# A change to a kernel

A Trainium2 kernel in Tile. Each change is traced through the code before it is run; then its result is given, and at the end why.

## The inputs

From the reference program:

~~~python
D_MODEL = 1024
BATCH = 1
SEQ = 256
DEPTH = 2
HEAD_DIM = 64
ROPE_THETA = 10000.0
NEG_INF = -1e30
BIG_SCORE = 1e30
LN_EPS = 1e-5
Q_BLOCK = 128
A_HEADS = 4
A_VDIM = 2 * HEAD_DIM
B_HEADS = 8
B_KV_HEADS = 2
IDX_HEADS = 4
IDX_DIM = 64
DSA_TOPK = 256
DSA_Q_CHUNK = 64
C_HEADS = 8
MOBA_BLOCK = 256
MOBA_TOPK = 3
MOBA_Q_CHUNK = 16
D_HEADS = 8
D_KV_HEADS = 2
NSA_CMP_LEN = 32
NSA_CMP_STRIDE = 16
NSA_SLC_BLOCK = 64
NSA_SLC_TOPK = 16
NSA_WINDOW = 512
NSA_PHI_HIDDEN = 256
NSA_Q_CHUNK = 32
F_DENSE = 2816
N_EXPERTS = 8
TOP_K = 2
F_EXPERT = 3584
MOE_BLOCK = 256
DN_ALPHA = (2 * DEPTH) ** 0.25
DN_BETA = (8 * DEPTH) ** -0.25
N_EVEN = (DEPTH + 1) // 2
N_ODD = DEPTH // 2
A_QK = A_HEADS * 2 * HEAD_DIM
A_V = A_HEADS * A_VDIM
B_Q = B_HEADS * HEAD_DIM
B_KV = B_KV_HEADS * HEAD_DIM
I_Q = IDX_HEADS * IDX_DIM
EVEN_SIZES = (A_QK, A_QK, A_V, B_Q, B_KV, B_KV, I_Q, IDX_DIM, IDX_HEADS)
P_EVEN = sum(EVEN_SIZES)
D_MIX_EVEN = A_V + B_Q
C_QKV = C_HEADS * HEAD_DIM
def setup_inputs(seed: int = 0) -> dict:
    key = jax.random.key(seed)
    keys = iter(jax.random.split(key, 32))
    def nrm(shape, scale):
        return jax.random.normal(next(keys), shape, F32) * scale
    d = D_MODEL
    return {
        'x': nrm((BATCH, SEQ, d), 1.0),
        'ev_w_in': nrm((N_EVEN, d, P_EVEN), d ** -0.5),
        'ev_w_out': nrm((N_EVEN, D_MIX_EVEN, d), D_MIX_EVEN ** -0.5 * DN_BETA),
        'dif_lambda': nrm((N_EVEN, 4, HEAD_DIM), 0.1),
        'dif_subln': 1.0 + nrm((N_EVEN, A_VDIM), 0.05),
        'ffd_w_gate': nrm((N_EVEN, d, F_DENSE), d ** -0.5),
        'ffd_w_up': nrm((N_EVEN, d, F_DENSE), d ** -0.5),
        'ffd_w_down': nrm((N_EVEN, F_DENSE, d), F_DENSE ** -0.5 * DN_BETA),
        'od_w_in': nrm((N_ODD, d, P_ODD), d ** -0.5),
        'od_w_out': nrm((N_ODD, D_MIX_ODD, d), D_MIX_ODD ** -0.5 * DN_BETA),
        'nsa_gate_b': nrm((N_ODD, D_HEADS * 3), 0.01),
        'nsa_pe': nrm((N_ODD, 2, NSA_CMP_LEN, HEAD_DIM), 0.1),
        'nsa_phi_w1': nrm((N_ODD, 2, NSA_CMP_LEN * HEAD_DIM, NSA_PHI_HIDDEN), (NSA_CMP_LEN * HEAD_DIM) ** -0.5),
        'nsa_phi_w2': nrm((N_ODD, 2, NSA_PHI_HIDDEN, HEAD_DIM), NSA_PHI_HIDDEN ** -0.5),
        'moe_w_router': nrm((N_ODD, d, N_EXPERTS), d ** -0.5),
        'moe_b_router': nrm((N_ODD, N_EXPERTS), 0.01),
        'moe_w_gate': nrm((N_ODD, N_EXPERTS, d, F_EXPERT), d ** -0.5),
        'moe_w_up': nrm((N_ODD, N_EXPERTS, d, F_EXPERT), d ** -0.5),
        'moe_w_down': nrm((N_ODD, N_EXPERTS, F_EXPERT, d), F_EXPERT ** -0.5 * DN_BETA),
        'ln_mix_g': 1.0 + nrm((DEPTH, d), 0.05),
        'ln_mix_b': nrm((DEPTH, d), 0.02),
        'ln_ffn_g': 1.0 + nrm((DEPTH, d), 0.05),
        'ln_ffn_b': nrm((DEPTH, d), 0.02),
    }
def setup_inputs(seed=0):
    import zlib
    import numpy as np
    out = dict(_drawn_inputs(seed))
    spreads = {}
    factors = {'dif_lambda': 8.0,
     'dif_subln': 4.201,
     'nsa_gate_b': 64.0,
     'nsa_pe': 6.195,
     'moe_b_router': 21.673}
    for name, (base, spread) in spreads.items():
        noise = np.random.default_rng([zlib.crc32(name.encode()), seed]).standard_normal(out[name].shape)
        drawn = base * np.exp(spread * noise) if base else spread * noise
        out[name] = jnp.asarray(drawn.astype(out[name].dtype))
    for name, factor in factors.items():
        out[name] = (out[name] * factor).astype(out[name].dtype)
    return out
~~~

## The kernel

This version passes the check below. Parts that the changes do not touch are left out, as marked.

~~~python
import math
from contextlib import ExitStack, contextmanager, nullcontext
import concourse.bass as bass
import concourse.tile as tile
from concourse import mybir
from concourse._compat import with_exitstack
F32 = mybir.dt.float32
F32R = mybir.dt.float32r
BF16 = mybir.dt.bfloat16
U32 = mybir.dt.uint32
I32 = mybir.dt.int32
AF = mybir.ActivationFunctionType
ALU = mybir.AluOpType
AX = mybir.AxisListType
P = 128
S = 256
D = 1024
NT = 2
KD = D // P
NEG = -1e30
GONE = -3e38
F_DENSE = 2816
NE = 8
F_EXP = 3584
EPS = 1e-5
ALPHA = 4 ** 0.25
LAM_INIT = 0.8 - 0.6 * math.exp(0.0)
TOPK = 64
NCMP = 15
# ... lines 30 to 36 stand in the diff
                  moe_w_router, moe_b_router, moe_w_gate, moe_w_up, moe_w_down,
                  ln_mix_g, ln_mix_b, ln_ffn_g, ln_ffn_b, rope_tab, out):
    nc = tc.nc
    PSUM = bass.MemoryType.PSUM
    def mkpool(name, bufs=1, side="left", **kw):
        return tc.tile_pool(name=name, bufs=bufs, side=side, reuse_waits="tile", **kw)
    const = ctx.enter_context(mkpool("const"))
    wraw = ctx.enter_context(mkpool("wraw", NRAW))
    act = ctx.enter_context(mkpool("act"))
    wsplit = ctx.enter_context(mkpool("wsplit", NSPLIT))
    fctx = ctx.enter_context(ExitStack())
    split_pools = [wsplit] * NSPLIT
    nsplit = [0]
    NEXTRA = 2 * (8 - NSPLIT)
    @contextmanager
    def more_raw(name, n, first=0):
        with mkpool(name, n) as pool:
            raw_pools.append((pool, n))
            nraw[0] = first
            yield
            raw_pools.pop()
            nraw[0] = 0
    @contextmanager
    def more_split(name, side="left", first=0):
        with mkpool(name, 8 - NSPLIT, side) as pool:
            split_pools.extend([pool] * (8 - NSPLIT))
            nsplit[0] = first
            yield
            del split_pools[NSPLIT:]
            nsplit[0] = 0
    lnp = fctx.enter_context(mkpool("lnp"))
    fr = fctx.enter_context(mkpool("fr"))
    raw_pools = [(wraw, NRAW)]
    nraw = [0]
    xt = act.tile([P, NT, D], F32, tag="res", name="x0", bufs=2)
    rt = const.tile([P, NT, 5, 32], F32, name="rt")
    colrow = const.tile([P, P], F32, name="colrow")
    nc.gpsimd.iota(colrow, pattern=[[1, P]], base=0, channel_multiplier=-1, allow_small_or_imprecise_dtypes=True)
    ident = const.tile([P, P], F32, name="ident")
    nc.vector.tensor_scalar(ident, colrow, 0.0, None, op0=ALU.is_equal)
    identb = const.tile([P, P], BF16, name="identb")
    nc.vector.tensor_copy(identb, ident)
    causalb = const.tile([P, P], BF16, name="causalb")
    nc.vector.tensor_scalar(causalb, colrow, 0.0, NEG, op0=ALU.is_gt, op1=ALU.mult)
    loads = []
    def raw_tile():
        n = nraw[0] % sum(b for _, b in raw_pools)
        nraw[0] += 1
        for pool, b in raw_pools:
            if n < b:
                return pool.tile([P, 1024], F32, tag="raw", name="raw")
            n -= b
    def load_raw(src, kt, n):
        raws = []
        step = max(1, min(kt, 1024 // n))
        for k0 in range(0, kt, step):
            kk = min(step, kt - k0)
            raw = raw_tile()
            rv = raw[:, :kk * n]
            ld = nc.sync.dma_start(rv.rearrange("p (k n) -> p k n", n=n),
                                   src[k0 * P:(k0 + kk) * P, :].rearrange("(k p) n -> p k n", p=P))
            loads.append(ld.ins)
            raws.append((rv, kk, n))
        return raws
    def behind(ins):
        return tc.issue_after(ins) if ins is not None else nullcontext()
    def split_w(raws, after=()):
        ps_ = []
        for i, (rv, kk, n) in enumerate(raws):
            w = kk * n
            pool = split_pools[nsplit[0] % len(split_pools)]
            nsplit[0] += 1
            wh = pool.tile([P, 1024], F32R, tag="wh", name="wh")
            wl = pool.tile([P, 1024], F32R, tag="wl", name="wl")
            nc.scalar.copy(wh[:, :w], rv)
            with behind(after[i] if i < len(after) else None):
                nc.vector.tensor_tensor(wl[:, :w], rv, wh[:, :w].bitcast(F32), ALU.subtract)
            for k in range(0, w, n):
                ps_.append((wh[:, k:k + n], wl[:, k:k + n]))
        return ps_
    def load_w(src, kt, n, after=()):
        return split_w(load_raw(src, kt, n), after)
    def mm3(ps, pairs, first=True, last=True):
        n = len(pairs)
        for i, ((ah, al), (wh, wl)) in enumerate(pairs):
            nc.tensor.matmul(ps, ah, wh, start=first and i == 0, stop=False)
            nc.tensor.matmul(ps, ah, wl, start=False, stop=False)
            nc.tensor.matmul(ps, al, wh, start=False, stop=last and i == n - 1)
    lowed = []
    def split_psum(hi, lo, ps, scale=None):
        if scale is None:
            nc.scalar.copy(hi, ps)
            lowed.append(nc.vector.tensor_tensor(lo, ps, hi.bitcast(F32), ALU.subtract).ins)
# ... lines 130 to 132 left out
    def transposed(pool, tag, src, hi, lo, n):
        for i0 in range(0, n, 4):
            m = min(4, n - i0)
            ps = pool.tile([P, 4, P], F32, tag=tag, name="tps")
            for i in range(m):
                nc.tensor.transpose(ps[:, i], src[:, (i0 + i) * P:(i0 + i + 1) * P], ident)
            split_psum(hi[:, i0:i0 + m], lo[:, i0:i0 + m], ps[:, :m])
    def parts_tiles():
        return [(fr.tile([P, KD, P], F32R, tag="xTh", name="xTh", bufs=3),
                 fr.tile([P, KD, P], F32R, tag="xTl", name="xTl", bufs=3)) for _ in range(NT)]
    def parts(tiles, k):
        return tiles[0][:, k], tiles[1][:, k]
    def x_parts(src):
        ts = (fr.tile([P, KD, P], F32R, tag="xTh", name="xTh", bufs=3),
              fr.tile([P, KD, P], F32R, tag="xTl", name="xTl", bufs=3))
        transposed(at, "sp", src, ts[0], ts[1], KD)
        return [parts(ts, k) for k in range(KD)]
    def rsqrt(pool, v, scale, eps, w):
# ... lines 151 to 153 left out
        nc.vector.tensor_scalar(m, v, -0.5 * scale, -0.5 * eps, op0=ALU.mult, op1=ALU.add)
        nc.vector.tensor_scalar(q.bitcast(I32), m.bitcast(I32), 1, 2, op0=ALU.logical_shift_left,
                                op1=ALU.logical_shift_right)
        nc.vector.tensor_scalar(y.bitcast(I32), q.bitcast(I32), -1.0, float(0x5f3759df - 0x00400000),
                                op0=ALU.mult, op1=ALU.add)
        for _ in range(3):
            if w == 1:
                nc.vector.tensor_scalar(q, y, y, m, op0=ALU.mult, op1=ALU.mult)
                nc.vector.tensor_scalar(y, q, 1.5, y, op0=ALU.add, op1=ALU.mult)
            else:
                nc.vector.tensor_tensor(q, y, y, ALU.mult)
                nc.vector.tensor_tensor(q, q, m, ALU.mult)
                nc.vector.scalar_tensor_tensor(y, q, 1.5, y, op0=ALU.add, op1=ALU.mult)
        return y
    def ln_rows(l, i, q=nc.gpsimd, alloc=None):
        g, b = [alloc() if alloc else lnp.tile([P, D], F32, tag=n, name=n) for n in ("lng", "lnb")]
        gv, bv_ = ((ln_mix_g, ln_mix_b), (ln_ffn_g, ln_ffn_b))[i]
        q.dma_start(g, gv[l:l + 1, :].to_broadcast([P, D]))
        q.dma_start(b, bv_[l:l + 1, :].to_broadcast([P, D]))
# ... lines 173 to 181 left out
    def normalize(z, mu, r, g, b, y):
        cs = [slice(h * 512, (h + 1) * 512) for h in range(2)]
        for c in cs:
            nc.vector.scalar_tensor_tensor(y[:, c], z[:, c], mu, g[:, c], op0=ALU.subtract, op1=ALU.mult)
        for c in cs:
            last = nc.vector.scalar_tensor_tensor(y[:, c], y[:, c], r, b[:, c], op0=ALU.mult, op1=ALU.add)
        normed.append(last.ins)
    def layer_norm(z, g, b, y=None):
        mu, r = layer_stats(z)
        normalize(z, mu, r, g, b, z if y is None else y)
# ... lines 192 to 195 left out
    def bank(shape=(P, 512), name="bk"):
        return at.tile(list(shape), F32, tag="sp" if name in TAGS else "at", name=name)
    def mbank(name, tag="mm"):
        return mm.tile([P, 512], F32, tag=tag, name=name)
    def out_weights(wo):
        ws = []
        for c in range(2):
            cs = slice(c * 512, (c + 1) * 512)
            raws = load_raw(wo[0:512, cs], 4, 512)
            for k0 in range(0, 4, 2):
                raw = raw_tile()
                for g_ in range(2):
                    nc.sync.dma_start(
                        raw[g_ * 64:g_ * 64 + 64].rearrange("p (r n) -> p r n", n=512),
                        wo[512 + g_ * 256 + k0 * 64:640 + g_ * 256 + k0 * 64, cs].rearrange("(r d) n -> d r n", d=64))
                raws.append((raw, 2, 512))
            ws.append(split_w(raws))
        return ws
    def mixer_out(ws, mp_, res, y, t, order, z=None):
        z = y[:, t] if z is None else z
        ps = [mbank("mops", "mo") for _ in range(2)]
        for i in order:
            for c in range(2):
                mm3(ps[c], [(parts(mp_[t], k), ws[c][k]) for k in range(4 * i, 4 * i + 4)],
                    first=i == order[0], last=i == order[1])
        for c in range(2):
            cs = slice(c * 512, (c + 1) * 512)
            nc.vector.scalar_tensor_tensor(z[:, cs], res[:, t, cs], ALPHA, ps[c], op0=ALU.mult, op1=ALU.add)
        return layer_norm(z, *gb, y[:, t])
    def project(xp, src, n, consume, raws=None, after=()):
        w = split_w(raws or load_raw(src, KD, n), after)
        for t in range(NT):
            ps = mbank("mmps")
            mm3(ps[:, :n], list(zip(xp[t], w)))
            consume(t, ps)
    def rope(pool, ps, nh, t, dst, scaled=False, gqa=False):
        cos = rt[:, t, 3 if scaled else 0]
        sin = rt[:, t, 4 if scaled else 1]
# ... lines 234 to 241 left out
        for j, op in ((0, ALU.subtract), (1, ALU.add)):
# ... lines 243 to 249 left out
    def evac(dst, src):
        flip[0] ^= 1
        if flip[0]:
            nc.scalar.copy(dst, src)
        else:
            nc.vector.tensor_copy(dst, src)
    def to_heads(dst, srcs, t):
        ps = bank((P, 4, P), "hps")
        for i, s in enumerate(srcs):
            nc.tensor.transpose(ps[:, i], s, ident)
        evac(dst[:, :, t * P:(t + 1) * P], ps[:, :len(srcs)])
    def to_blocks(dst, srcs, t):
        ps = bank((P, 4, P), "hps")
        for i, s in enumerate(srcs):
            nc.tensor.transpose(ps[:, i], s, ident)
        for half in range(2):
            r = slice(half * 64, half * 64 + 64)
            evac(dst[r, :, half, t * P:(t + 1) * P], ps[r, :len(srcs)])
    def blocks_tile(pool, n, name):
        b = pool.tile([P, n, 2, S], F32, name=name)
# ... lines 270 to 274 left out
    def softmax8(pool, qT, kb_, kslot, qt, maskb, sums):
        nk = (qt + 1) * P
        ns = 512 // (2 * nk)
        nm = pool.tile([P, 8], F32, tag="nm", name="nm", bufs=3)
        e = [pool.tile([P, 4, S], F32, tag="e", name="e", bufs=NE_) for _ in range(2)]
        mk = maskb.shape[-1]
        for s0 in range(0, 4, ns):
# ... lines 282 to 287 left out
            nc.vector.tensor_reduce(nm[:, 2 * s0:2 * (s0 + ns)], ps, axis=AX.X, op=ALU.max, negate=True)
            for j in range(2 * ns):
                i = 2 * s0 + j
                nc.scalar.activation(e[i // 4][:, i % 4, :nk], ps[:, j], AF.Exp, bias=nm[:, i:i + 1],
# ... lines 292 to 297 left out
    def pv_T(pool, oT, e, qt, vsl, shared, first=True, last=True):
        for kb in range(qt + 1):
            for half in range(2):
                ps = bank((P, 4, P), "ptps")
                for s_ in range(4):
                    nc.tensor.transpose(ps[:, s_], e[s_ // 2][:, s_ % 2 * 2 + half, kb * P:(kb + 1) * P], ident)
                pT = pool.tile([P, 4, P], F32, tag="pT", name="pT", bufs=3)
                evac(pT, ps)
                o = oT[half * 64:half * 64 + 64]
                end = last and kb == qt
                if shared:
                    nc.tensor.matmul(o, vsl(half, kb), pT, start=first and kb == 0, stop=end, skip_group_check=True)
                else:
                    for s_ in range(4):
                        nc.tensor.matmul(o[:, s_], vsl(2 * s_ + half, kb), pT[:, s_],
                                         start=first and kb == 0 and s_ == 0, stop=end, skip_group_check=True)
    def weighted(pool, q, kb_, kslot, qt, maskb, gate_=None):
# ... lines 315 to 318 left out
        if gate_ is not None:
# ... lines 320 to 323 left out
    wr = const.tile([P, KD, NE], F32, name="wr")
    br = const.tile([P, NE], F32, name="br")
    w0 = ev_w_in[0]
    raws = []
    for t in range(NT):
        nc.sync.dma_start(xt[:, t], x[0, t * P:(t + 1) * P, :])
        raws += load_raw(w0[t * 512:(t + 1) * 512, 2048:2560], 4, 512)
    nc.sync.dma_start(rt, rope_tab.rearrange("(t p) c f -> p t c f", p=P))
# ... lines 332 to 339 left out
    iqT = ap.tile([P, 2, S], F32, name="iqT")
    ikB = blocks_tile(ap, 1, "ikB")
    iw = ap.tile([P, NT, 4], F32, name="iw")
    bqT = ap.tile([P, 4, S], F32, name="bqT")
    aqT = ap.tile([P, 4, S], F32, name="aqT")
# ... lines 345 to 347 left out
    def c_b(t, ps):
# ... lines 349 to 351 left out
        nc.scalar.copy(bv[:, t], ps[:, 128:256])
# ... lines 353 to 361 left out
        def f(t, ps):
            r = roped()
            rope(ap, ps, 8, t, r, scaled, gqa)
            to(dst, pairs_of(r), t)
        return f
    project(xp, None, 512, c_b, raws)
# ... lines 368 to 386 left out
        for _ in range(TOPK // 8):
# ... lines 388 to 436 left out
        ps = bank((P, 4, P), "dtps")
# ... lines 438 to 478 left out
    with more_split("splitf", "right", NSPLIT), mkpool("ffn") as fp, more_raw("rawf", NEXTRA):
        g, b = gb
        KF = F_DENSE // P
        x1p.append(x_parts(x1[:, 1]))
        hT = [(fp.tile([P, KF, P], F32R, name=f"hTh{t}"), fp.tile([P, KF, P], F32R, name=f"hTl{t}"))
              for t in range(NT)]
        for c0 in range(0, F_DENSE, 512):
            n = min(512, F_DENSE - c0)
            ln0, ln1 = normed[-2:]
            wg = load_w(ffd_w_gate[0][:, c0:c0 + n], KD, n, (None, None, None, ln0) if c0 == 0 else ())
            wu = load_w(ffd_w_up[0][:, c0:c0 + n], KD, n, (ln0, ln0, ln1, ln1) if c0 == 0 else ())
            for t in range(NT):
                pg = mbank("pg")
                mm3(pg[:, :n], list(zip(x1p[t], wg)))
                pu = mbank("pu", "mo")
# ... lines 494 to 497 left out
                k0 = c0 // P
# ... lines 499 to 504 left out
        for k0, t in steps:
            if k0 not in wds:
                wds[k0] = load_w(ffd_w_down[0][k0 * P:(k0 + 2) * P, :], 2, D)
            for c in range(2):
                cs = slice(c * 512, (c + 1) * 512)
                mm3(pd[t][c], [((hT[t][0][:, k0 + i], hT[t][1][:, k0 + i]), (wds[k0][i][0][:, cs], wds[k0][i][1][:, cs]))
                               for i in range(2)], first=k0 == 0, last=k0 + 2 == KF)
            if k0 + 2 == KF:
                for c in range(2):
                    cs = slice(c * 512, (c + 1) * 512)
# ... lines 515 to 548 left out
    def c_dq(t, ps):
        raw = roped()
# ... lines 551 to 562 left out
    def c_w(t, ps):
        nc.scalar.copy(vsw[:, t, 1], ps[:, 128:256])
# ... lines 565 to 568 left out
        nc.vector.tensor_tensor(g, ps[:, 256:280], gateb, ALU.add)
        nc.vector.tensor_scalar(g, g, -80.0, None, op0=ALU.max)
        nc.scalar.activation(g, g, AF.Exp, scale=-1.0)
        nc.vector.tensor_scalar(g, g, 1.0, None, op0=ALU.add)
        nc.vector.reciprocal(g, g)
    selm = ap.tile([P, NT, 64], F32, name="selm")
    with tc.issue_after(turned):
        for a in range(NT):
            nc.vector.tensor_copy(selm[:, a], ident[:, a::2])
        pet = bank((P, 32), "pet")
        nc.tensor.transpose(pet, pe32, ident[:32, :32])
# ... lines 580 to 589 left out
        for q in range(4):
            r = slice(q * 32, q * 32 + 32)
            nc.vector.tensor_tensor(fold[r], ident[r, q * 32:q * 32 + 30],
                                    ident[r, q * 32 + 30:q * 32 + 31].to_broadcast([32, 30]), ALU.add)
    def compress():
# ... lines 595 to 603 left out
        nc.scalar.copy(km, kp)
# ... lines 605 to 613 left out
        hp = bank((P, 2, S), "hp")
        for z in range(2):
            for q in range(4):
                raw = raw_tile()
                rv = raw.rearrange("p (k n) -> p k n", n=S)
# ... lines 619 to 622 left out
        hs = ap.tile([P, 2, S], F32, tag="rope_u", name="cmp_hs", bufs=2)
        nc.vector.tensor_copy(hs, hp)
        ht = bank((P, 4, 32), "ht")
        for m in range(4):
            nc.tensor.matmul(ht[:, m, :30], hs[:, m // 2, m % 2 * P:(m % 2 + 1) * P], fold, start=True, stop=True)
# ... lines 628 to 631 left out
        nc.vector.tensor_scalar(u, u, 0.044715, 1.0, op0=ALU.mult, op1=ALU.add)
# ... lines 633 to 635 left out
        nc.vector.tensor_scalar(u, u, 1.0, None, op0=ALU.add)
# ... lines 637 to 660 left out
    nc.gpsimd.iota(cval, pattern=[[P, NT], [-16, NCMP]], base=-31, channel_multiplier=1,
# ... lines 662 to 667 left out
    def compressed():
# ... lines 669 to 675 left out
        for qt in range(NT):
            nc.vector.tensor_tensor(ec[:, qt, :, :, :NCMP], cps[:, qt, :, :, :NCMP],
                                    cneg[:, qt, None, None, :].to_broadcast([P, 2, 4, NCMP]), ALU.add)
# ... lines 679 to 683 left out
        nc.vector.tensor_reduce(mx, ev, axis=AX.X, op=ALU.add)
# ... lines 685 to 690 left out
    def nsa_start(qt):
        oT = mbank("oT", "mo").rearrange("p (s q) -> p s q", q=P)
        for i, kb_ in ((0, ksB), (1, kwB)):
            e = weighted(lp, drT, kb_, lambda s: 0, qt, causalb, gates(qt, 1 + i))
            pv_T(lp, oT, e, qt, gv(i), True, first=i == 0, last=False)
        return oT
    def nsa_end(qt, oT):
        pcT = bank((P, 2, P), "pcT")
        for g in range(2):
            nc.tensor.transpose(pcT[:, g], ec[:, qt, g].rearrange("p a n -> p (a n)"), ident)
        pc = ap.tile([P, 2, P], F32, tag="pc", name="pc", bufs=1)
        evac(pc, pcT)
# ... lines 703 to 712 left out
    x3 = act.tile([P, NT, D], F32, tag="res", name="x3", bufs=2)
    iota8 = act.tile([P, NE], F32, name="iota8")
    nc.gpsimd.iota(iota8, pattern=[[1, NE]], base=0, channel_multiplier=0, allow_small_or_imprecise_dtypes=True)
    assign = act.tile([P, NT, NE], BF16, name="assign")
    weight = act.tile([P, NT, NE], F32, name="weight")
    posm = act.tile([P, NT, NE], F32, name="posm")
    before = act.tile([P, P], BF16, name="before")
    nc.vector.tensor_scalar(before, colrow, 0.0, None, op0=ALU.is_gt)
    ones = act.tile([P, P], BF16, name="ones")
    nc.vector.memset(ones, 1.0)
    gwr = act.tile([P, KD, NE], F32, name="gwr")
    s1 = act.tile([P, NE], F32, name="s1")
    s0 = act.tile([P, NE], F32, name="s0")
    def router_weights():
        ps = bank((P, 2, NE), "rsps")
        for i, row in enumerate(gb):
            for k0 in range(0, KD, 4):
                pt = bank((P, 4, P), "rtps")
                for k in range(4):
                    nc.tensor.transpose(pt[:, k], row[:, (k0 + k) * P:(k0 + k + 1) * P], ident)
                rT = lp.tile([P, 4, P], F32, tag="pT", name="rowT", bufs=3)
                evac(rT, pt)
                for k in range(4):
                    nc.tensor.matmul(ps[:, i], rT[:, k], wr[:, k0 + k], start=k0 + k == 0, stop=k0 + k == KD - 1)
                if i == 0:
                    nc.vector.tensor_tensor(gwr[:, k0:k0 + 4], wr[:, k0:k0 + 4], rT[:, :, :NE], ALU.mult)
        nc.vector.tensor_copy(s1, ps[:, 0])
        nc.vector.tensor_tensor(s0, ps[:, 1], br, ALU.add)
    zcopy, weighed = [], []
    def router(t, z, mu, r, xT):
        for i0 in range(0, KD, 4):
            ps = rbank((P, 4, P), "x3ps")
            for i in range(4):
                nc.tensor.transpose(ps[:, i], z[:, (i0 + i) * P:(i0 + i + 1) * P], ident)
            zcopy.append(nc.scalar.copy(xT[:, i0:i0 + 4], ps).ins)
        lg = rbank((P, NE), "lg")
        for k in range(KD):
            nc.tensor.matmul(lg, xT[:, k], gwr[:, k], start=k == 0, stop=k == KD - 1)
        L = act.tile([P, NE], F32, tag="L", name="L", bufs=2)
        mr = act.tile([P, 1], F32, tag="ln_mr", name="ln_mr", bufs=2)
        nc.vector.scalar_tensor_tensor(mr, mu, -1.0, r, op0=ALU.mult, op1=ALU.mult)
        nc.vector.scalar_tensor_tensor(L, s1, mr, s0, op0=ALU.mult, op1=ALU.add)
        nc.vector.scalar_tensor_tensor(L, lg, r, L, op0=ALU.mult, op1=ALU.add)
        m8 = act.tile([P, 8], F32, tag="rm8", name="rm8", bufs=2)
        i8 = act.tile([P, 8], U32, tag="ri8", name="ri8", bufs=2)
        nc.vector.max(m8, L)
        nc.vector.max_index(i8, m8, L)
        idx = act.tile([P, 2], F32, tag="ridx", name="ridx", bufs=2)
        nc.vector.tensor_copy(idx, i8[:, 0:2])
        o1 = act.tile([P, 2, NE], F32, tag="ro", name="ro", bufs=2)
        nc.vector.tensor_tensor(o1, iota8[:, None, :].to_broadcast([P, 2, NE]),
                                idx[:, :, None].to_broadcast([P, 2, NE]), ALU.is_equal)
        nc.vector.tensor_tensor(assign[:, t], o1[:, 0], o1[:, 1], ALU.add)
        cnt = rbank((P, 2, NE), "cnt")
        for i in range(t + 1):
            nc.tensor.matmul(cnt[:, 0], before if i == t else ones, assign[:, i], start=i == 0, stop=i == t)
        nc.vector.scalar_tensor_tensor(posm[:, t], assign[:, t], -4096.0, cnt[:, 0], op0=ALU.mult, op1=ALU.add)
# ... lines 770 to 772 left out
        nc.vector.tensor_scalar(w[:, 0:1], w[:, 1:2], 1.0, None, op0=ALU.add)
# ... lines 774 to 776 left out
        weighed.append(nc.vector.scalar_tensor_tensor(weight[:, t], o1[:, 1], w[:, 1:2], weight[:, t],
                                                      op0=ALU.mult, op1=ALU.add).ins)
# ... lines 779 to 789 left out
    project(xp, w1[:, 1024:1536], 512, lambda t, ps: nc.scalar.copy(cv[:, t], ps))
# ... lines 791 to 794 left out
    zs = [fr.tile([P, D], F32, tag=tag, name="z", bufs=3) for tag in ("xTh", "xTl")]
# ... lines 796 to 800 left out
    router(0, zs[0], *mu_r, lp.tile([P, KD, P], F32, tag="e", name="zT", bufs=NE_))
# ... lines 802 to 804 left out
    for i in range(NRAW2):
# ... lines 806 to 808 left out
    gu = ctx.enter_context(mkpool("gu", 4, space=PSUM))
    yp = ctx.enter_context(mkpool("yp", 2, space=PSUM))
    tr = ctx.enter_context(mkpool("tr", 2, space=PSUM))
    mp = ctx.enter_context(mkpool("moe"))
    def trb(shape, name):
        return tr.tile(list(shape), F32, tag="tr", name=name)
    rbank = trb
    iota = mp.tile([P, P], F32, name="iota")
    nc.gpsimd.iota(iota, pattern=[[1, P]], base=0, channel_multiplier=0, allow_small_or_imprecise_dtypes=True)
    xh = act.tile([P, NT, D], F32R, tag="res", name="x3h", bufs=2)
    xl = mp.tile([P, NT, D], F32R, name="x3l")
    total = router(1, zs[1], *mu_r, mp.tile([P, KD, P], F32, tag="xeh", name="zT", bufs=3))
    for t in range(NT):
        with tc.issue_after(zcopy[-1]):
            nc.scalar.copy(xh[:, t], x3[:, t])
    lows = []
    def x3_low(ins):
        with tc.issue_after(ins):
            for t in range(NT):
                lows.append(nc.vector.tensor_tensor(xl[:, t], x3[:, t], xh[:, t].bitcast(F32), ALU.subtract).ins)
    for t in range(NT):
        nc.tensor.matmul(total, ones, assign[:, t], start=t == 0, stop=t == NT - 1)
    most = mp.tile([P, 1], F32, name="most")
    nc.vector.tensor_reduce(most, total, axis=AX.X, op=ALU.max)
    NS = NE - 1
    key = mp.tile([P, NE], F32, name="key")
    nc.vector.scalar_tensor_tensor(key, total, 8.0, iota8, op0=ALU.mult, op1=ALU.add)
    onehot = mp.tile([P, NS, NS], F32, name="onehot")
    rank = mp.tile([P, NS], F32, name="rank")
    nc.vector.tensor_tensor(onehot, key[:, None, 1:].to_broadcast([P, NS, NS]),
                            key[:, 1:, None].to_broadcast([P, NS, NS]), ALU.is_gt)
    nc.vector.tensor_reduce(rank, onehot, axis=AX.X, op=ALU.add)
    nc.vector.tensor_tensor(onehot, rank[:, None, :].to_broadcast([P, NS, NS]),
                            iota8[:, 0:NS, None].to_broadcast([P, NS, NS]), ALU.is_equal)
    def by_rank(name, src, n):
        tmp = mp.tile([P, NT, NS, NS], F32, tag="bytmp", name="bytmp", bufs=1)
        dst = mp.tile([P, n, NS], F32, name=name)
        nc.vector.tensor_tensor(tmp[:, :n], src[:, :, None, :].to_broadcast([P, n, NS, NS]),
                                onehot[:, None].to_broadcast([P, n, NS, NS]), ALU.mult)
        nc.vector.tensor_reduce(dst, tmp[:, :n], axis=AX.X, op=ALU.add)
        return dst
    posr = by_rank("posr", posm[:, :, 1:], NT)
    weightr = by_rank("weightr", weight[:, :, 1:], NT)
    idxr = by_rank("idxr", iota8[:, None, 1:], 1)
    keyr = by_rank("keyr", key[:, None, 1:], 1)
    idxi = mp.tile([P, NS], I32, name="idxi")
    nc.vector.tensor_copy(idxi, idxr[:, 0])
    SMALL = 64
    nc.vector.tensor_scalar(keyr[:, 0, 4:5], keyr[:, 0, 4:5], 0.125, float(P - SMALL), op0=ALU.mult, op1=ALU.add)
    nc.vector.tensor_tensor(most, most, keyr[:, 0, 4:5], ALU.max)
# ... lines 859 to 872 stand in the diff
                                               op0=ALU.add, op1=ALU.is_equal)
        if then:
            then(last.ins)
        xe = []
        for src, nm in ((xh, "xeh"), (xl, "xel")):
            dst = [mp.tile([P, KD, P], F32R, tag=nm, name=nm, bufs=3) for _ in range(n)]
            for k0 in range(0, KD, 2):
                ps = trb((P, 2, n, P), "xeps")
                for k in range(2):
                    for t in range(NT):
                        nc.tensor.matmul(ps[:, k], src[:, t, (k0 + k) * P:(k0 + k + 1) * P], d[:, t, :n],
                                         start=t == 0, stop=t == NT - 1)
                for i in range(n):
                    (nc.scalar.copy if then and src is xh else evac)(dst[i][:, k0:k0 + 2], ps[:, :, i])
            xe.append(dst)
        ps = trb((P, 4, P), "dps")
        for i in range(n):
            for t in range(NT):
                nc.tensor.transpose(ps[:, 2 * i + t], d[:, t, i].bitcast(F32), ident)
        gp = trb((P, 2), "gp")
        for i, r in enumerate(rs):
            for t in range(NT):
                nc.tensor.matmul(gp[:, i:i + 1], d[:, t, i].bitcast(F32), columns(r)[1][:, t],
                                 start=t == 0, stop=t == NT - 1)
        gs = mp.tile([P, 2], F32, tag="gs", name="gs", bufs=2)
        nc.vector.tensor_copy(gs[:, :n], gp[:, :n])
        res = {}
        for i, r in enumerate(rs):
            dT = mp.tile([P, NT, P], F32R, tag="dT", name="dT", bufs=3)
            evac(dT, ps[:, 2 * i:2 * i + 2])
# ... lines 903 to 914 stand in the diff
                for t in range(NT):
                    for j, src in enumerate((xh, xl)):
                        nc.tensor.matmul(ps[:, k], src[:, t, (k0 + k) * P:(k0 + k + 1) * P], d[:, t, 0:SMALL],
                                         start=t == 0 and j == 0, stop=t == NT - 1 and j == 1)
            evac(xs[:, k0:k0 + 4], ps)
# ... lines 920 to 986 stand in the diff
        nc.scalar.activation(yh, y, AF.Copy, scale=gs)
        nc.vector.scalar_tensor_tensor(yl, y, gs, yh.bitcast(F32), op0=ALU.mult, op1=ALU.subtract)
        return yh, yl
    def combine(ys, gs, dT, first):
        for c in range(2):
            cs = slice(c * 512, (c + 1) * 512)
            rows = slice(0, P)
            if len(ys) == 2:
                yh, yl = split_y(ys[c], gs)
            else:
                rows = slice(c * SMALL, (c + 1) * SMALL)
                if c == 0:
                    yh, yl = split_y(ys[0], gs)
            for t in range(NT):
                ps = trb((P, 512), "cps")
                nc.tensor.matmul(ps, dT[rows, t], yh[rows], start=True, stop=False)
                nc.tensor.matmul(ps, dT[rows, t], yl[rows], start=False, stop=True)
                if first:
                    nc.vector.scalar_tensor_tensor(acc[:, t, cs], x3[:, t, cs], ALPHA, ps, op0=ALU.mult, op1=ALU.add)
# ... lines 1006 to 1034 stand in the diff
    beyond = nc.values_load(mosti[0:1, 0:1], min_val=0, max_val=S)
    with tc.If(beyond > P):
        experts(True)
    g, b = ln_rows(1, 1, nc.sync, raw_tile)
    for t in (1, 0):
        z = acc[:, t]
        mu, r = layer_stats(z)
        cs = [slice(h * 512, (h + 1) * 512) for h in range(2)]
        if t == 0:
            normalize(z, mu, r, g, b, z)
        else:
            mr = act.tile([P, 1], F32, tag="ln_mr", name="ln_mr", bufs=2)
            nc.vector.scalar_tensor_tensor(mr, mu, -1.0, r, op0=ALU.mult, op1=ALU.mult)
            for c, eng in zip(cs, (nc.gpsimd, nc.vector)):
                nc.scalar.activation(z[:, c], z[:, c], AF.Identity, bias=mr, scale=r)
                eng.tensor_tensor(z[:, c], z[:, c], g[:, c], ALU.mult)
                eng.tensor_tensor(z[:, c], z[:, c], b[:, c], ALU.add)
        for c in cs:
# ... lines 1053 to 1057 left out
_OUTS = [((1, S, D), 'float32')]
def _rope_table():
    import numpy as np
    inv = np.float32(10000.0) ** (-np.arange(0, 64, 2, dtype=np.float32) / np.float32(64))
    ang = np.arange(S, dtype=np.float32)[:, None] * inv[None, :].astype(np.float32)
# ... lines 1063 to 1065 left out
def kernel(**inputs):
# ... lines 1067 to 1073 left out
    for name in _INS + ['rope_table']:
        a = _rope_table() if name == 'rope_table' else _np.ascontiguousarray(inputs[name])
        arrays[f"in_{name}_dram"] = a
        args.append(nc.dram_tensor(f"in_{name}_dram", a.shape, _mybir.dt.from_np(a.dtype), kind="ExternalInput").ap())
    for i, (shape, dtype) in enumerate(_OUTS):
        dt = _mybir.dt.from_np(_np.dtype(dtype))
        args.append(nc.dram_tensor(f"out_{i}_dram", shape, dt, kind="ExternalOutput").ap())
# ... lines 1081 to 1084 left out
~~~

## The check

Each version is built for the chip and then run in the instruction-level simulator with its race detector on. The run must end, and the outputs must be finite and agree with the reference within bounds. A version can fail by a data race, a semaphore race, a deadlock, NaN or inf, wrong values, a read of memory that it has not written, or a refusal by the build. The simulator fills memory that was never written with NaN and refuses most reads of bytes that still belong to an earlier tile. Tile gives a tile its slot at its first write; tiles of one tag take their slots in the order in which the code first writes them, while other ready work may be reordered; a deadlock over slots is found when the kernel is built.

## Change 1, to the kernel above

~~~diff
--- before.py
+++ after.py
@@ -30,7 +30,7 @@
 TPG = 1
 NRAW = 4
 NSPLIT = 5
-NRAW2 = 20
+NRAW2 = 19
 @with_exitstack
 def hybrid_kernel(ctx, tc, x, ev_w_in, ev_w_out, dif_lambda, dif_subln, ffd_w_gate, ffd_w_up, ffd_w_down,
                   od_w_in, od_w_out, nsa_gate_b, nsa_pe, nsa_phi_w1, nsa_phi_w2,
@@ -859,14 +859,13 @@
     mosti = mp.tile([P, 1], I32, name="mosti")
     nc.vector.tensor_scalar(mosti, most, 0.49, None, op0=ALU.add)
     acc = x3
-    ORDER = (None, 4, 0, 1, 5, 2, 3, 6)
-    def small(r):
-        return r is not None and r >= 4
+    LARGE, FEW = (None, 0, 1, 2, 3), (4, 5, 6)
+    PATTERN = "LLSLSLLS" * 4
     def columns(r):
         return (posm[:, :, 0:1], weight[:, :, 0:1]) if r is None else (posr[:, :, r:r + 1], weightr[:, :, r:r + 1])
     def dispatch(rs, base, then=None):
         n = len(rs)
-        d = mp.tile([P, NT, 2, P], F32R, tag="d", name="d", bufs=1)
+        d = mp.tile([P, NT, 2, P], F32R, tag="h", name="d", bufs=2)
         for t in range(NT):
             for i, r in enumerate(rs):
                 last = nc.vector.tensor_scalar(d[:, t, i], iota, float(base(r) - 4096), columns(r)[0][:, t],
@@ -903,12 +902,12 @@
             res[r] = ([(xe[0][i][:, k], xe[1][i][:, k]) for k in range(KD)], gs[:, i:i + 1], dT)
         return res
     def dispatch_small(r):
-        d = mp.tile([P, NT, P], F32R, tag="d", name="d_s", bufs=1)
+        d = mp.tile([P, NT, P], F32R, tag="h", name="d_s", bufs=2)
         for t in range(NT):
             for h in range(2):
                 nc.vector.tensor_scalar(d[:, t, h * SMALL:(h + 1) * SMALL], iota[:, 0:SMALL], -4096.0,
                                         columns(r)[0][:, t], op0=ALU.add, op1=ALU.is_equal)
-        xs = mp.tile([P, KD, SMALL], F32, tag="xeh", name="xs", bufs=3)
+        xs = mp.tile([P, KD, SMALL], F32, tag="xs", name="xs", bufs=1)
         for k0 in range(0, KD, 4):
             ps = trb((P, 4, SMALL), "xeps")
             for k in range(4):
@@ -920,67 +919,102 @@
         gp = trb((P, 1), "gp")
         for t in range(NT):
             nc.tensor.matmul(gp, d[:, t].bitcast(F32), columns(r)[1][:, t], start=t == 0, stop=t == NT - 1)
-        gs = mp.tile([P, 2], F32, tag="gs", name="gs", bufs=2)
+        gs = mp.tile([P, 2], F32, tag="gs_s", name="gs_s", bufs=1)
         nc.vector.tensor_copy(gs[:, 0:1], gp)
         ps = trb((P, NT, P), "dps")
         for t in range(NT):
             nc.tensor.transpose(ps[:, t], d[:, t].bitcast(F32), ident)
-        dT = mp.tile([P, NT, P], F32R, tag="dT", name="dT", bufs=3)
+        dT = mp.tile([P, NT, P], F32R, tag="dT_s", name="dT_s", bufs=1)
         evac(dT, ps)
         return {r: (xs, gs[:, 0:1], dT)}
-    NC = F_EXP // 512
+    CHUNKS = [(c, min(1024, F_EXP - c)) for c in range(0, F_EXP, 1024)]
     def weights_of(e):
         ws = (moe_w_gate, moe_w_up, moe_w_down)
         if isinstance(e, int):
             return [w[0, e] for w in ws]
         return [w[0, bass.ds(e, 1)].rearrange("o d f -> (o d) f") for w in ws]
-    def gate_up(ws, c, xe, after=((), ())):
-        cs = slice(c * 512, (c + 1) * 512)
-        wg = load_w(ws[0][:, cs], KD, 512, after[0])
-        wu = load_w(ws[1][:, cs], KD, 512, after[1])
-        pg = gu.tile([P, 512], F32, tag="gu", name="pg")
-        mm3(pg, list(zip(xe, wg)))
-        pu = gu.tile([P, 512], F32, tag="gu", name="pu")
-        mm3(pu, list(zip(xe, wu)))
-        h = mp.tile([P, 512], F32, tag="h", name="h", bufs=2)
-        nc.scalar.activation(h, pg, AF.Silu)
-        nc.vector.tensor_tensor(h, h, pu, ALU.mult)
-        return h
+    def halves(w, n):
+        return [w[:, j:j + 512] for j in range(0, n, 512)]
     def whole(raws):
         return [rv[:, k:k + n] for rv, kk, n in raws for k in range(0, kk * n, n)]
-    def gate_up_small(ws, c, xs):
-        cs = slice(c * 512, (c + 1) * 512)
-        wg = whole(load_raw(ws[0][:, cs], KD, 512))
-        wu = whole(load_raw(ws[1][:, cs], KD, 512))
-        ps = gu.tile([P, 512], F32, tag="gu", name="pgu")
-        for k in range(KD):
-            for i, w in enumerate((wg, wu)):
-                nc.tensor.matmul(ps[i * SMALL:(i + 1) * SMALL], xs[:, k], w[k], start=k == 0, stop=k == KD - 1)
-        h = mp.tile([P, 512], F32, tag="h", name="h_s", bufs=2)
-        nc.scalar.activation(h[:SMALL], ps[:SMALL], AF.Silu)
-        nc.vector.tensor_tensor(h[:SMALL], h[:SMALL], ps[SMALL:], ALU.mult)
-        return h
-    def down(ws, c, h, ys):
-        wd = load_w(ws[2][c * 512:(c + 1) * 512, :], 4, D)
-        hh = mp.tile([P, 4, P], F32R, tag="hTh", name="hTh", bufs=2)
-        hl = mp.tile([P, 4, P], F32R, tag="hTl", name="hTl", bufs=2)
-        transposed(*((gu, "gu") if TPG else (tr, "tr")), h, hh, hl, 4)
-        for k in range(4):
-            for n in range(2):
-                cs = slice(n * 512, (n + 1) * 512)
-                mm3(ys[n], [((hh[:, k], hl[:, k]), (wd[k][0][:, cs], wd[k][1][:, cs]))],
-                    first=c == 0 and k == 0, last=c == NC - 1 and k == 3)
-    def down_small(ws, c, h, ys):
-        wd = whole(load_raw(ws[2][c * 512:(c + 1) * 512, :], 4, D))
-        ps = gu.tile([P, 4, SMALL], F32, tag="gu", name="tps")
-        for k in range(4):
-            nc.tensor.transpose(ps[:, k], h[:SMALL, k * P:(k + 1) * P], ident[:SMALL, :SMALL])
-        hT = mp.tile([P, 4, SMALL], F32, tag="hTh", name="hT_s", bufs=2)
-        evac(hT, ps)
-        for k in range(4):
-            for n in range(2):
-                nc.tensor.matmul(ys[0][n * SMALL:(n + 1) * SMALL], hT[:, k], wd[k][:, n * 512:(n + 1) * 512],
-                                 start=c == 0 and k == 0, stop=c == NC - 1 and k == 3)
+    def hbuf(name):
+        return mp.tile([P, 512], F32, tag="h", name=name, bufs=2)
+    def gate_up(ws, c0, n, xe, mid, after=()):
+        raws = [load_raw(w[:, c0:c0 + n], KD, n) for w in ws[:2]]
+        banks = []
+        for i, nm in enumerate(("pg", "pu")):
+            ps = [gu.tile([P, 512], F32, tag="gu", name=nm) for _ in range(n // 512)]
+            k = 0
+            for m, raw in enumerate(raws[i]):
+                for wh, wl in split_w([raw], after[m:m + 1] if i == 0 else ()):
+                    for p_, h_, l_ in zip(ps, halves(wh, n), halves(wl, n)):
+                        mm3(p_, [(xe[k], (h_, l_))], first=k == 0, last=k == KD - 1)
+                    k += 1
+                    if i == 0 and k == 2:
+                        mid()
+            banks.append(ps)
+        hs = []
+        for pg in banks[0]:
+            hs.append(hbuf("h"))
+            nc.scalar.activation(hs[-1], pg, AF.Silu)
+        for h, pu in zip(hs, banks[1]):
+            nc.vector.tensor_tensor(h, h, pu, ALU.mult)
+        return hs
+    def gate_up_small(ws, c0, n, xs, mid):
+        step = max(1, 1024 // n)
+        ps = [gu.tile([P, 512], F32, tag="gu", name="pgu") for _ in range(n // 512)]
+        for k0 in range(0, KD, step):
+            rows = slice(k0 * P, (k0 + step) * P)
+            wg, wu = [whole(load_raw(w[rows, c0:c0 + n], step, n)) for w in ws[:2]]
+            for k in range(step):
+                for j, p_ in enumerate(ps):
+                    for i, w in enumerate((wg, wu)):
+                        nc.tensor.matmul(p_[i * SMALL:(i + 1) * SMALL], xs[:, k0 + k], halves(w[k], n)[j],
+                                         start=k0 + k == 0, stop=k0 + k == KD - 1)
+                if k0 + k == 1:
+                    mid()
+        hs = []
+        for p_ in ps:
+            h = hbuf("h_s")
+            nc.scalar.activation(h[:SMALL], p_[:SMALL], AF.Silu)
+            nc.vector.tensor_tensor(h[:SMALL], h[:SMALL], p_[SMALL:], ALU.mult)
+            hs.append(h)
+        return hs
+    def turn(hs):
+        ts = []
+        for h in hs:
+            hh = mp.tile([P, 4, P], F32R, tag="hTh", name="hTh", bufs=2)
+            hl = mp.tile([P, 4, P], F32R, tag="hTl", name="hTl", bufs=2)
+            transposed(tr, "tr", h, hh, hl, 4)
+            ts += [(hh[:, k], hl[:, k]) for k in range(4)]
+        return ts
+    def turn_small(hs):
+        ts = []
+        for h in hs:
+            ps = trb((P, 4, SMALL), "tps")
+            for k in range(4):
+                nc.tensor.transpose(ps[:, k], h[:SMALL, k * P:(k + 1) * P], ident[:SMALL, :SMALL])
+            hT = mp.tile([P, 4, SMALL], F32, tag="hTh", name="hT_s", bufs=2)
+            evac(hT, ps)
+            ts += [hT[:, k] for k in range(4)]
+        return ts
+    def down(ws, c0, n, ts, ys):
+        raws = load_raw(ws[2][c0:c0 + n, :], n // P, D)
+        for k, raw in enumerate(raws):
+            (wh, wl), = split_w([raw])
+            for y, h_, l_ in zip(ys, halves(wh, D), halves(wl, D)):
+                mm3(y, [(ts[k], (h_, l_))], first=c0 == 0 and k == 0, last=c0 + n == F_EXP and k == n // P - 1)
+    def down_small(ws, c0, n, ts, y):
+        wd = whole(load_raw(ws[2][c0:c0 + n, :], n // P, D))
+        ps = gu.tile([P, 512], F32, tag="gu", name="pds")
+        for k, w in enumerate(wd):
+            for i in range(2):
+                nc.tensor.matmul(ps[i * SMALL:(i + 1) * SMALL], ts[k], w[:, i * 512:(i + 1) * 512],
+                                 start=k == 0, stop=k == n // P - 1)
+        if c0 == 0:
+            nc.scalar.copy(y, ps)
+        else:
+            nc.vector.tensor_tensor(y, y, ps, ALU.add)
     def split_y(y, gs):
         yh = mp.tile([P, 512], F32R, tag="hTh", name="yh", bufs=2)
         yl = mp.tile([P, 512], F32R, tag="hTl", name="yl", bufs=2)
@@ -1006,29 +1040,49 @@
                 else:
                     nc.vector.tensor_tensor(acc[:, t, cs], acc[:, t, cs], ps, ALU.add)
     def experts(over):
-        base = lambda r: (SMALL if small(r) else P) if over else 0
-        pend = []
+        base = lambda r: (SMALL if r in FEW else P) if over else 0
+        queues = {"L": [(r, i) for r in (LARGE + FEW if over else LARGE) for i in range(len(CHUNKS))],
+                  "S": [] if over else [(r, i) for r in FEW for i in range(len(CHUNKS))]}
+        units = [queues[q].pop(0) for q in ("L" * 32 if over else PATTERN)]
+        behind_of = {None: (0, 1), 1: (2, 3), 3: (4, 5), 5: (6,)} if over else {None: (0, 1), 1: (2, 3)}
+        turns, pend, state = [], [], {}
         disp = dispatch((None,), base, None if over else x3_low)
-        groups = {1: (4, 0), 3: (1, 5), 5: (2, 3), 7: (6,)} if over else {2: (0, 1), 5: (2, 3)}
-        for p, r in enumerate(ORDER):
+        def mid():
+            while turns:
+                turns.pop()()
+        def start(r):
             e = 0 if r is None else nc.values_load(idxi[0:1, r:r + 1], engines=(mybir.EngineType.SP,),
                                                    min_val=1, max_val=NE - 1)
-            ws = weights_of(e)
-            sm = small(r) and not over
-            xe, gs, dT = disp.pop(r)
-            ys = [yp.tile([P, 512], F32, tag="y", name="y") for _ in range(1 if sm else 2)]
-            for c in range(NC):
-                afters = [((weighed[0],) * 3 + (lows[-1],), (lows[-1],) * 4)] if p == 0 and c == 0 and not over else []
-                h = gate_up_small(ws, c, xe) if sm else gate_up(ws, c, xe, *afters)
-                for f in pend:
-                    f()
-                pend = [lambda ws=ws, c=c, h=h, ys=ys, sm=sm: (down_small if sm else down)(ws, c, h, ys)]
-                if c == 3:
-                    if p + 1 < NE and small(ORDER[p + 1]) and not over:
-                        disp.update(dispatch_small(ORDER[p + 1]))
-                    if p + 1 in groups:
-                        disp.update(dispatch(groups[p + 1], base))
-            pend.append(lambda ys=ys, gs=gs, dT=dT, p=p: combine(ys, gs, dT, p == 0 and not over))
+            if r in FEW and not over:
+                disp.update(dispatch_small(r))
+                y = [mp.tile([P, 512], F32, tag="y_s", name="y_s", bufs=1)]
+            else:
+                y = [yp.tile([P, 512], F32, tag="y", name="y") for _ in range(2)]
+            state[r] = (weights_of(e), y, *disp.pop(r))
+        for u, (r, i) in enumerate(units):
+            sm = r in FEW and not over
+            c0, n = CHUNKS[i]
+            if i == 0:
+                start(r)
+            ws, ys, xe, gs, dT = state[r]
+            if sm:
+                hs = gate_up_small(ws, c0, n, xe, mid)
+            else:
+                hs = gate_up(ws, c0, n, xe, mid,
+                             (weighed[0],) * 3 + (lows[-1],) * 5 if u == 0 and not over else ())
+            for f in pend:
+                f()
+            ts = []
+            turns.append(lambda ts=ts, hs=hs, sm=sm: ts.extend((turn_small if sm else turn)(hs)))
+            if sm:
+                pend = [lambda ws=ws, c0=c0, n=n, ts=ts, ys=ys: down_small(ws, c0, n, ts, ys[0])]
+            else:
+                pend = [lambda ws=ws, c0=c0, n=n, ts=ts, ys=ys: down(ws, c0, n, ts, ys)]
+            if i == 1 and r in behind_of:
+                disp.update(dispatch(behind_of[r], base))
+            if i == len(CHUNKS) - 1:
+                pend.append(lambda ys=ys, gs=gs, dT=dT, r=r: combine(ys, gs, dT, r is None and not over))
+        mid()
         for f in pend:
             f()
     experts(False)
~~~

### Trace

1. Hunks in order.
- `NRAW2` goes 20 to 19: one fewer 4 KiB raw slot.
- `ORDER` and `small` go; `LARGE`, `FEW` and `PATTERN` come.
- `dispatch`'s `d` moves from its own tag "d" (bufs=1) to tag "h" (bufs=2).
- `dispatch_small`: `d_s` also moves to "h". `xs` gets tag "xs", `gs` gets "gs_s" and `dT` gets "dT_s", one slot each.
- `NC` becomes `CHUNKS`. `gate_up`, `gate_up_small`, `down` and `down_small` are rewritten. Transposes move to `turn` and `turn_small`, on the PSUM pool `tr`. `down_small` accumulates in an SBUF tile `y_s`.
- `experts` becomes a list of units, with `mid()` running the deferred turns.

2. Unit lists. `CHUNKS` is (0,1024), (1024,1024), (2048,1024), (3072,512), so four per expert. "LLSLSLLS" holds 5 L and 3 S. Four repeats give 20 L = 5 experts × 4 and 12 S = 3 × 4, so `queues[q].pop(0)` never empties early. The first units are u0=(None,0), u1=(None,1), u2=(4,0), u3=(None,2), u4=(4,1). With `over`, 8 × 4 = 32 L. The indices close.

3. Space. Per partition: minus 4096 (raw), minus 2048 ("d"), plus 2048 (`xs`: 8·64·4), plus 1024 (`dT_s`: 2·128·4), plus 2048 (`y_s`), plus a padded `gs_s`. `d` is 2·2·128·4 = 2048 bytes, equal to `h` at 512·4, so "h" does not grow. The sum falls by about 1 KiB.

4. PSUM. `gu` 4, `yp` 2 and `tr` 2 make 8 banks. A full `gate_up` unit takes two `pg` and two `pu`, which are all four `gu` slots. The `pg` slots are freed by Silu, the `pu` slots by the multiply. Both follow in the same function and need "h" tiles, so "h" is the next thing to examine.

5. Slots of "h", first trips. `disp = dispatch((None,), ...)` writes `d` into one slot. Its readers are the xeps matmuls, the dps transposes and the gp matmuls, all inside `dispatch`, so that slot comes free. In u0, `gate_up` writes `hs[0]` and `hs[1]` (n = 1024, so two banks). The second takes `d`'s slot after the dispatch ends. Then `turns.append(lambda ...)` only records the transposes of these two tiles; nothing is emitted yet. This trip is sound.

6. Trip u1=(None,1). Inside `gate_up`, at `if i == 0 and k == 2: mid()` the u0 turn is emitted: for each h, `transposed(tr, "tr", h, hh, hl, 4)`. That reads u0's two h tiles and frees both slots. At the end of `gate_up` the u1 tiles take both "h" slots. The pending `down` of u0 runs, and u1's turn is appended, not emitted. Then `if i == 1 and r in behind_of` holds: r is None, i is 1, and `behind_of[None]` is (0, 1). So `dispatch((0, 1), base)` is emitted now.

7. What does that `d` wait for? Its first write, `nc.vector.tensor_scalar(d[:, t, i], iota, ...)`, needs an "h" slot. Both slots hold u1's `hs[0]` and `hs[1]`. A tile is released only after all of its accessors, and the last readers of these two are the transposes in `turn`, emitted in u2's `mid()`. That is later in the code than `d`. By itself this is not yet fatal, since ready work may be reordered ahead of a waiting instruction. The question is whether those transposes can move ahead of the dispatch.

8. What do the u1 turn's transposes need? They read `h` (written), `ident`, and a fresh PSUM tile `ps = pool.tile(..., tag=tag, name="tps")` with pool `tr` and tag "tr". The dispatch uses the same tag: `trb` is `tr.tile(list(shape), F32, tag="tr", ...)`. `dispatch((0,1))` makes four "xeps" tiles for `xh`, four for `xl`, one "dps" and one "gp", ten in all. They come before u1's "tps" tiles in the code. Tiles of one tag are first written in code order, so "tps" cannot be written before the first "xeps".

9. What writes the first "xeps"? `nc.tensor.matmul(ps[:, k], src[:, t, ...], d[:, t, :n], ...)`, which reads the new `d`. The chain is therefore:
- `d` of (0,1) waits for a slot of "h", held by u1's `hs`;
- u1's `hs` are released by u1's transposes;
- those transposes wait for their "tr" tile, which follows ten "tr" tiles of the dispatch;
- the first of those ten is written by a matmul that reads `d`.
This closes on itself.

10. Could something break the ring? Could u1 leave a slot of "h" unused? No: `CHUNKS[1]` has n = 1024, so `n // 512` gives two banks and `hs` two tiles. Could `mid()` have run for u1 first? No: its only calls before the dispatch are in u1's own `gate_up`, before `turns.append` for u1. Could the `tr` count of 2 help? No: the order is of first writes within the tag, whatever slots are free. Is the former arrangement different? Yes: `d` had its own tag "d", free of `h`, and the deferred transposes went through `gu` because the printed conditional took that branch with `TPG = 1`; now both links exist.

11. The same shape comes again at u2=(4,0). `start(4)` calls `dispatch_small(4)` before `gate_up_small`, so `d_s` in "h" is asked for while u1's tiles are still unturned, and its "xeps" in "tr" precede the turn. The `over` path also repeats it: u1=(None,1) with `behind_of[None]`.

12. Other places, briefly. `turn` fills `ts` before the pending `down` reads it, because `mid()` runs inside `gate_up`, before `for f in pend`. `hTh` and `hTl` have two slots and two tiles are written, so down's reads follow. `gate_up_small` keeps two groups of one bank in quadrants 0-1 and 2-3. The PSUM page clears `has_written` per bank and quadrant, so their two starts do not disturb each other. `down_small` starts and stops each group within one unit and adds in SBUF; its first trip, c0 == 0, writes all 128 rows of `y_s`. These close.

13. Weighing. No space, operand or value fault was met. The ring in steps 7 to 9 holds on every schedule, as it rests on slot release and the first-write order of "tr", and it falls in the first expert's second unit. The forecast is that the builder finds a deadlock over slots while placing `d` of `dispatch((0, 1))`.

Verdict before the run: it deadlocks (chance of passing: 4 in 100).

### Result

The version deadlocked.

~~~text
DeadlockException: Deadlock detected!
Tile raw_5366 (needed by I-5367, InstDMACopy from kernel.py::96) is waiting for a slot of tag 'raw' (without tag= or offset=, a tile's tag is its name) of pool 'mraw17' (bufs=1); all of that tag's slots are held by raw_5264.
Tile raw_5448 (needed by I-5449, InstDMACopy from kernel.py::96) is waiting for a slot of tag 'raw' (without tag= or offset=, a tile's tag is its name) of pool 'mraw18' (bufs=1); all of that tag's slots are held by raw_5266.
Tile raw_5450 (needed by I-5451, InstDMACopy from kernel.py::96) is waiting for a slot of tag 'raw' (without tag= or offset=, a tile's tag is its name) of pool 'wraw' (bufs=4); all of that tag's slots are held by raw_5272, raw_5274, raw_5298, raw_5300.
Tile raw_5458 (needed by I-5459, InstDMACopy from kernel.py::96) is waiting for a slot of tag 'raw' (without tag= or offset=, a tile's tag is its name) of pool 'mraw0' (bufs=1); all of that tag's slots are held by raw_5306.
Tile raw_5460 (needed by I-5461, InstDMACopy from kernel.py::96) is waiting for a slot of tag 'raw' (without tag= or offset=, a tile's tag is its name) of pool 'mraw1' (bufs=1); all of that tag's slots are held by raw_5308.
Tile raw_5462 (needed by I-5463, InstDMACopy from kernel.py::96) is waiting for a slot of tag 'raw' (without tag= or offset=, a tile's tag is its name) of pool 'mraw2' (bufs=1); all of that tag's slots are held by raw_5314.
Tile raw_5464 (needed by I-5465, InstDMACopy from kernel.py::96) is waiting for a slot of tag 'raw' (without tag= or offset=, a tile's tag is its name) of pool 'mraw3' (bufs=1); all of that tag's slots are held by raw_5316.
Tile d_5118 (needed by I-5119, InstTensorScalarPtr from kernel.py::871) is waiting for a slot of tag 'h' of pool 'moe' (bufs=2); all of that tag's slots are held by h_5016, h_5018.
[cut]
~~~

## Trying a fix

Steps 6 to 9, and 11 for `d_s`, found it: `d_5118`, written by I-5119, waits for tag 'h' of pool 'moe', held by `h_5016` and `h_5018`. The raw lines likely follow from it; the message is cut. Both dispatches need the recorded turn emitted first.

~~~diff
--- before.py
+++ after.py
@@ -1055,4 +1055,5 @@
                                                    min_val=1, max_val=NE - 1)
             if r in FEW and not over:
+                mid()
                 disp.update(dispatch_small(r))
                 y = [mp.tile([P, 512], F32, tag="y_s", name="y_s", bufs=1)]
@@ -1080,4 +1081,5 @@
                 pend = [lambda ws=ws, c0=c0, n=n, ts=ts, ys=ys: down(ws, c0, n, ts, ys)]
             if i == 1 and r in behind_of:
+                mid()
                 disp.update(dispatch(behind_of[r], base))
             if i == len(CHUNKS) - 1:
~~~

Each `mid()` now puts the transposes before the dispatch, so the "h" slots and the "tr" order follow the code. The early turn needs two `hTh` and `hTl` slots; the preceding `down` that reads the older ones is already emitted. Later `mid()` calls find an empty list until the next turn is recorded. No tile grows, so the space total stays. Slots of `dT_s`, `y_s` and `xeh` were counted in code order and close. What remains is a second fault hidden by the deadlock, such as a register limit. Chance of passing: 85 in 100.

The patched version passed the check.

With the recorded turns emitted before both kinds of dispatch the deadlock is gone, and no second fault showed; the patched version was not run on a chip. The patch cures the fault for the check. It gives up placing those turns inside the next unit's `gate_up` or `gate_up_small`. The call before `dispatch_small` empties nothing at `start(4)` but matters at `start(6)`, after the 1024-wide unit (2, 2). Neither hunk was tested alone.

## Why change 1 failed

Two rules decide: a slot is released after all of a tile's accessors, and tiles of one tag are first written in code order. Deferring the last readers of "h" deadlocks when a new "h" tile comes before the turn in the code with no slot free, and the readers themselves must wait for work that reads that new tile. Before the change, `d` had its own tag and the deferred transposes went through "gu", so neither wait existed.

On a chip. The build stops while the instructions are being ordered, so no program exists and nothing reaches a chip.

The trace in hindsight. One clause of step 10 is wrong: the calls of `mid()` before the dispatch are not only in u1's own `gate_up`, since u0's `gate_up` calls it too, but `turns` is empty then, so the step's answer stands. Steps 7 to 9 decided it. The recounts agree: 20 L and 12 S units, ten "tr" tiles in the dispatch, and two `h` tiles for n = 1024.

The first run settles the slot wait on "h"; the printed lines of the message do not show the wait on "tr", which rests on the code; that the dispatch was that of (0, 1) is likely, and the patched version's pass supports it. The repeats in step 11 were not seen to fail by themselves, since the build stopped. In the patched version both kinds of dispatch have a `mid()` in front of them, and the pass agrees with step 12, which found the other places closed. No deciding step rested on left-out lines.

To carry over. When a tile is moved into a tag shared with tiles whose last readers are deferred, check whether it is first written before those readers are emitted while no slot is free, and whether those readers wait, for example through another tag's write order, on work that needs the new tile.
